# A change to a kernel

A Trainium2 kernel in raw Bass. Each change is traced through the code before it is run; then its result is given, and at the end why.

## The inputs

From the reference program:

~~~python
D_MODEL = 1024
BATCH = 1
SEQ = 512
DEPTH = 2
N_EVEN = (DEPTH + 1) // 2
N_ODD = DEPTH // 2
NORM_EPS = 1e-6
RG_WIDTH = D_MODEL
RG_HEADS = 8
RG_HEAD_DIM = RG_WIDTH // RG_HEADS
RG_CONV = 4
RG_C = 8.0
RG_CONV_LEFT = 2
SC_WIDTH = D_MODEL
SC_CONV = 3
SC_CONV_LEFT = 1
EVEN_IN = 2 * RG_WIDTH + 4 * SC_WIDTH
EVEN_MIX = RG_WIDTH + SC_WIDTH
GLA_HEADS = 4
GLA_KEY = D_MODEL // 2
GLA_VAL = D_MODEL
GLA_DK = GLA_KEY // GLA_HEADS
GLA_DV = GLA_VAL // GLA_HEADS
GLA_RANK = 16
GLA_NORMALIZER = 16.0
GLA_CHUNK = 64
ODD_IN = 2 * GLA_KEY + 2 * GLA_VAL + 2 * GLA_RANK
N_A_LAYERS = DEPTH // 2
N_B_LAYERS = DEPTH - N_A_LAYERS
HEAD_DIM = 64
SB_HEADS = D_MODEL // HEAD_DIM
NSA_HEADS = D_MODEL // HEAD_DIM
NSA_KV_HEADS = 4
NSA_GROUP = NSA_HEADS // NSA_KV_HEADS
N_BRANCHES = 3
ROPE_DIMS = HEAD_DIM // 4
ROPE_THETA = 500000.0
D_FF = -(-8 * D_MODEL // (3 * 256)) * 256
Q_BLOCK = 128
SEL_Q_BLOCK = 64
CMP_BLOCK = 32
CMP_STRIDE = 16
CMP_HIDDEN = 4 * HEAD_DIM
SEL_BLOCK = 64
def setup_inputs(seed=0):
    out = dict(first_inputs(seed))
    for name, value in second_inputs(seed + 1).items():
        if name != "x":
            out[name + "_2"] = value
    return out
def setup_inputs(seed=0):
    import zlib
    import numpy as np
    out = dict(_drawn_inputs(seed))
    spreads = {}
    factors = {'rg_gate_b': 8.0,
     'ffn1_norm_2': 8.0,
     'mix_norm_2': 6.218,
     'ffn2_norm_2': 8.0,
     'kv_norm_2': 8.0,
     'nsa_k_norm_2': 8.0,
     'cmp_pos_k_2': 8.0,
     'cmp_pos_v_2': 36.208,
     'nsa_q_norm_2': 8.0}
    for name, (base, spread) in spreads.items():
        noise = np.random.default_rng([zlib.crc32(name.encode()), seed]).standard_normal(out[name].shape)
        drawn = base * np.exp(spread * noise) if base else spread * noise
        out[name] = __import__('jax').numpy.asarray(drawn.astype(out[name].dtype))
    for name, factor in factors.items():
        out[name] = (out[name] * factor).astype(out[name].dtype)
    return out
~~~

## The kernel

This version passes the check below. Parts that the changes do not touch are left out, as marked.

~~~python
from contextlib import ExitStack
import numpy as np
import concourse.bass as bass
from concourse import mybir
F32 = mybir.dt.float32
BF16 = mybir.dt.bfloat16
F32R = mybir.dt.float32r
U32 = mybir.dt.uint32
ACT = mybir.ActivationFunctionType
ALU = mybir.AluOpType
AX = mybir.AxisListType.X
P = 128
D = 1024
T = 512
DT = D // P
TT = T // P
EPS = 1e-6
RG_HEADS = 8
GLA_HEADS, GLA_DK, GLA_DV, GLA_RANK, GLA_CHUNK = 4, 128, 256, 16, 64
# ... lines 20 to 22 left out
HD = 64
SB_PAIRS = D // (2 * HD)
KV_HEADS = 4
N_CMP = (T - 32) // 16 + 1
NEG = -2.0 ** 100
RING = 4
HALVES = (12, 10)
SLOT = HALVES[0] * P
LOG_SET = "natural_log_exp_and_others"
# ... lines 32 to 45 left out
CONSTS = [
    ("g_even_pre", 8), ("g_even_post", 8), ("g_odd_pre", 8), ("g_odd_post", 8),
    ("g_ffn1_0", 8), ("g_ffn1_1", 8), ("g_mix_0", 8), ("g_mix_1", 8), ("g_ffn2_0", 8), ("g_ffn2_1", 8),
# ... lines 49 to 55 stand in the diff
CONST_AT = {}
_at = 0
# ... lines 58 to 70 left out
updates_done states_done o_done o_scaled o_turned o_wide mix_first
gate_scaled silu_done hidden_wide hidden_high hidden_ready
# ... lines 73 to 79 stand in the diff
           + [(m, k) for m in range(5) for k in (6, 7)] + [(m, k) for m in (5, 6, 7) for k in range(8)])
ODD_BANK = [6, 7, 0, 1, 2, 4, 5, 6]
# ... lines 82 to 86 left out
def build(nc, x_in, consts_in, gates_in, weights, out):
    ctx = ExitStack()
    with ctx:
        sem = {}
# ... lines 91 to 95 left out
        base = (nc.sbuf_base + 31) // 32 * 32
# ... lines 97 to 101 left out
        def at(name, cols, start, dt=F32):
            return nc.alloc_sbuf_tensor_at(name, [P, cols], dt, offset=base + 4 * start)
        def tiled(name, n, cols, start, dt=F32):
            return at(name, n * cols, start, dt)[:, :].rearrange("p (k t) -> p k t", t=cols)
        FREE = 19840
        ARENA = FREE + DT * T + 4 * SLOT
        for name, cols in (("consts", (N_CONSTS + 7) // 8 * 8), ("small", 16), ("masks", 2 * P), ("res", DT * T),
                           ("hi", DT * T), ("ring", RING * SLOT), ("root", T), ("rinv", T), ("acc", T), ("arena", ARENA)):
            put(name, cols)
        ARENA_AT = place["arena"]
        LO_AT = ARENA_AT + FREE
        W_AT = LO_AT + DT * T
        res = tiled("res", DT, T, place["res"])
        hi = tiled("hi", DT, T, place["hi"], F32R)
        lo = tiled("lo", DT, T, LO_AT, F32R)
# ... lines 117 to 122 left out
        root, rinv, acc = (at(name, T, place[name]) for name in ("root", "rinv", "acc"))
        small = at("small", 16, place["small"])
        troot, rtok, rtok2 = (small[:, n * TT:(n + 1) * TT] for n in range(3))
        arena = at("arena", ARENA, ARENA_AT)
# ... lines 127 to 129 left out
        ps = ctx.enter_context(nc.psum_tensor("ps", [P, 8, 512], F32))
        def con(name):
            at, n = CONST_AT[name]
            return consts[:, at:at + n]
        ident, ones = con("ident"), con("ones")
        eps = con("eps")
        class Region:
# ... lines 137 to 139 left out
            def take(self, cols):
                a = self.at
                self.at += cols
                assert self.at <= self.limit, (self.at, self.limit)
                return arena[:, a:a + cols]
# ... lines 145 to 148 left out
        for name, slots, cols in STREAM:
# ... lines 150 to 174 left out
        def square_act(act, s, t, src):
# ... lines 176 to 178 left out
            return nc.scalar.activation(square_bank(s), src, ACT.Square).then_inc(sem["square_ready"], 1)
# ... lines 180 to 203 left out
        def sums_pe(pe, s):
            pe.wait_ge(sem["square_added"], DT * STATS.index(s) + DT)
            if s in TOKENS:
                for t in range(TT):
                    mm = nc.tensor.matmul(ps[:, TOKEN_BANK, 2 * t:2 * t + 2], acc[:, t * P:(t + 1) * P], ones[:, 0:2],
                                          start=True, stop=True)
                mm.then_inc(sem["token_sums"], 1)
            if s in ROWS:
                nc.tensor.matmul(ps[:, SUM_BANK, :], ones, acc[:, :], start=True, stop=True).then_inc(sem["sumsq_ready"], 1)
# ... lines 213 to 232 left out
        def sums_read(pe, s):
            pe.wait_ge(sem["token_root"], TOKENS.index(s) + 1)
            if s in ROWS:
                pe.wait_ge(sem["root_ready"], ROWS.index(s) + 1)
        def split_slot(pool, name, i, j):
            cols = cols_of[name]
            high, low = (out_hi, out_lo) if name == "odd_out" else (w_hi, w_lo)
            pool.wait_ge(landed[j], 16 * i + 16 * (first[name] // RING + 1))
            pool.wait_ge(sem["slots_used"], RING * i + (first[name] + j + 1))
            pool.sem_inc(sem["split_begun"], 1)
            if name == "cmp_w1":
                nc.gpsimd.tensor_copy(w_raw[:, j % 2, 0:cols], ring[:, j, 0:cols]).then_inc(sem["w_ready"], 1)
                return
            nc.gpsimd.tensor_copy(high[:, j % 2, 0:cols], ring[:, j, 0:cols])
            pool.drain()
            nc.gpsimd.tensor_tensor(low[:, j % 2, 0:cols], ring[:, j, 0:cols], high[:, j % 2, 0:cols].bitcast(F32),
                                    ALU.subtract).then_inc(sem["w_ready"], 1)
# ... lines 250 to 254 left out
        def product(bank, j, kt, x_hi, x_lo, wait_tile=None, start=True, stop=True):
            for k in range(kt):
                if wait_tile is not None:
                    wait_tile(k)
                w = slice(k * P, (k + 1) * P)
                nc.tensor.matmul(bank, w_hi[:, j % 2, w], x_hi[:, k, :], start=(start and k == 0), stop=False)
                nc.tensor.matmul(bank, w_hi[:, j % 2, w], x_lo[:, k, :], start=False, stop=False)
                mm = nc.tensor.matmul(bank, w_lo[:, j % 2, w], x_hi[:, k, :], start=False, stop=(stop and k == kt - 1))
            mm.then_inc(sem["slots_used"], 1)
# ... lines 264 to 353 left out
        SB_COLS = [384, 384, 512]
# ... lines 355 to 359 left out
        r.at = (r.at + 7) // 8 * 8
        sp_hi, sp_lo = [], []
        for part in (sp_hi, sp_lo):
            for n, cols in enumerate((384, 384, 384, 512)):
                part.append(tiled(f"sp_{'hi' if part is sp_hi else 'lo'}_{n}", 2, cols, ARENA_AT + r.at, F32R))
# ... lines 365 to 378 left out
        rope = [ksq[:, n // 2, n % 2 * 256:n % 2 * 256 + TT * 64] for n in range(4)]
# ... lines 380 to 386 left out
        kn_row = con("k_norm").rearrange("p (b d) -> p b d", d=HD)
        r = Region(KEPT, FREE)
# ... lines 389 to 401 stand in the diff
        pr = arena[:, FREE:FREE + 8 * T].rearrange("p (b e n) -> p b e n", b=4, e=2)
        rq_c = rq.rearrange("p t (h o) -> p h t o", o=1)
        gts_i = gts.rearrange("p t (i h) -> p t i h", h=16)
        NSA_PARTS = [[(0, 3, 0)], [(0, 0, 384), (0, 2, 0)], [(1, 3, 0)], [(1, 0, 384), (1, 2, 0)], [(0, 1, 0), (1, 1, 256)]]
        NSA_KINDS = len(NSA_PARTS) + 1
        NSA_STEPS = SB_PAIRS * NSA_KINDS
# ... lines 408 to 411 left out
        def _(sp):
            def even_weight(i, s):
                cols = cols_of["even_in"]
                sp.dma_start(ring[:, s % RING, 0:cols], weights["even_in"][12 * i + s]).then_inc(landed[s % RING], 16)
# ... lines 416 to 419 left out
            for k in range(DT):
                sp.dma_start(res[:, k, :], x_in[:, k, :]).then_inc(x_landed[k], 16)
# ... lines 422 to 431 left out
            for name, slots, cols in STREAM:
# ... lines 433 to 442 left out
                with sp.Fori(0, slots // RING) as i:
                    for j in range(RING):
                        sp.wait_ge(sem["w_ready"], RING * i + (first[name] + j + 1))
                        sp.dma_start(ring[:, j, 0:cols], weights[name][RING * i + j]).then_inc(landed[j], 16)
            for t in range(DT):
                sp.wait_ge(sem["res_done"], RES["ffn2_1"] + DT + t + 1)
                sp.dma_start(out[:, t, :], res[:, t, :]).then_inc(sem["out_stored"], 16)
            sp.wait_ge(sem["out_stored"], 16 * DT)
        @block.tensor
        def _(pe):
            pe.sem_inc(sem["slots_used"], 2)
            pe.wait_ge(sem["const_landed"], 16)
            def even_channel(i, jj, c=None):
                x_hi, x_lo = (plain_hi, plain_lo) if c == 0 else (hi, lo)
                for n in range(6):
# ... lines 458 to 461 left out
                    tile_ready = None
                    if n == 0 and c == 0:
                        tile_ready = lambda k: pe.wait_ge(sem["plain_low"], k + 1)
                    if n == 0 and c == 1:
                        tile_ready = lambda k: pe.wait_ge(sem["even_low"], k + 1)
# ... lines 467 to 515 left out
            pe.wait_ge(sem["weights_gained"], 1)
# ... lines 517 to 783 left out
            tile_ready = x_ready(pe, "kv")
# ... lines 785 to 818 left out
            def cmp_rest(j):
# ... lines 820 to 836 left out
                elif j == 3:
# ... lines 838 to 840 left out
                    for pair in range(2):
                        mm = nc.tensor.transpose(ps[:, 6, pair * N_CMP:(pair + 1) * N_CMP],
                                                 kcn[0:N_CMP, pair * P:(pair + 1) * P], ident[0:N_CMP, 0:N_CMP])
                    mm.then_inc(sem["kc_turned"], 1)
# ... lines 845 to 882 stand in the diff
                    for t in range(TT):
                        for e in range(2):
                            rows = slice(64 * e, 64 * e + 64)
                            nc.tensor.matmul(ps[:, slot + e, t * N_CMP:(t + 1) * N_CMP], q_r[rows, p, t * P:(t + 1) * P],
                                             k_c3[rows, p // 2, :], start=(t == 0), stop=False, skip_group_check=True)
                    for e in range(2):
                        mm = nc.tensor.matmul(ps[:, slot + e, 0:TT * N_CMP], ident_1, neg_c_1, start=False, stop=True,
                                              skip_group_check=True)
                else:
                    for i, (br, t, at) in enumerate(NSA_PARTS[kind]):
                        for e in range(2):
                            rows = slice(64 * e, 64 * e + 64)
                            nc.tensor.matmul(ps[:, slot + e, at:at + (t + 1) * P], q_r[rows, p, t * P:(t + 1) * P],
                                             k_sw[rows, p // 2 + 4 * br, 0:(t + 1) * P], start=(i == 0), stop=False,
                                             skip_group_check=True)
                    for br, t, at in NSA_PARTS[kind]:
                        for e in range(2):
                            mm = nc.tensor.matmul(ps[:, slot + e, at + t * P:at + (t + 1) * P], ident_1, causal_1,
                                                  start=False, stop=True, skip_group_check=True)
                mm.then_inc(sem["z2_done"], 1)
# ... lines 903 to 908 stand in the diff
                for e in range(2):
                    for t in range(TT):
                        if kind == NSA_KINDS - 1:
                            mm = nc.tensor.transpose(ps[0:N_CMP, 4 + e, t * P:(t + 1) * P], pr_c[:, e, t, :], ident)
                        else:
                            mm = nc.tensor.transpose(ps[:, 4 + e, t * P:(t + 1) * P], pr[:, s % 4, e, t * P:(t + 1) * P], ident)
                mm.then_inc(sem["turned"], 1)
            def nsa_attend(s):
# ... lines 917 to 922 stand in the diff
                    for e in range(2):
# ... lines 924 to 928 left out
                for br, t, at in NSA_PARTS[kind]:
                    for t2 in range(t + 1):
                        for e in range(2):
                            nc.tensor.matmul(ps[64 * e:64 * e + 64, 6 + p % 2, t * P:(t + 1) * P],
                                             v_sw4[:, t2, p // 2 + 4 * br, :],
# ... lines 934 to 943 stand in the diff
            out_pe(pe, "nsa_out", mix2_hi, mix2_lo, 2 * DT, ("res_done", RES["nsa_out"]))
            ffn_pe("ffn2", 1, 3)
        @block.scalar
        def _(act):
# ... lines 948 to 952 left out
            nc.scalar.activation(lt[:, 1, :], lt[:, 0, :], ACT.Exp, scale=-1.0).then_inc(sem["log_ready"], 1)
# ... lines 954 to 959 left out
            def even_act(i, jj, c=None):
# ... lines 961 to 963 left out
                for n, (dst, func) in enumerate(dsts):
# ... lines 965 to 970 left out
                    if c == 0 and n in (2, 3):
                        for k in range(4 * n - 8, 4 * n - 4):
                            act.wait_ge(sem["even_scaled"], k + 1)
                            nc.scalar.activation(hi[:, k, :], even_tmp[k % 2], ACT.Copy).then_inc(sem["even_high"], 1)
# ... lines 975 to 980 left out
                for d in range(2):
                    nc.scalar.activation(rg[d], ps[:, 4 + 2 * d, :], ACT.Sigmoid, bias=par[:, 2 * d:2 * d + 1])
                    a = nc.scalar.activation(ig[:, d, :], ps[:, 5 + 2 * d, :], ACT.Sigmoid,
                                             bias=par[:, 2 * d + 1:2 * d + 2])
# ... lines 985 to 994 left out
                for d in range(2):
                    act.wait_ge(sem["factor_ready"], 4 * i + (2 * jj + d + 1))
                    nc.scalar.activation(rg[d], tg[d], ACT.Sqrt, scale=-1.0).then_inc(sem["root_b_ready"], 1)
            def y_highs(k0, k1):
                for k in range(k0, k1):
                    x_hi = hi[:, k, :] if k < DT else lo[:, k - DT, :]
                    nc.scalar.activation(x_hi, y_even[:, k, :], ACT.Copy).then_inc(sem["y_high"], 1)
# ... lines 1002 to 1092 left out
            def gla_high(h):
                for e in range(2):
                    act.wait_ge(sem["o_wide"], 2 * h + e + 1)
                    nc.scalar.activation(hi[:, 2 * h + e, :], hn[e], ACT.Copy).then_inc(sem["mix_high"], 1)
# ... lines 1097 to 1163 left out
            for s in range(SB_STEPS + 2):
# ... lines 1165 to 1168 left out
                if s < SB_STEPS:
                    l = lg[:, s % 2, :, 0:SB_COLS[s % 3]]
                    act.drain()
                    nc.scalar.activation(l, l, ACT.Ln, bias=1.0).then_inc(sem["log_done"], 1)
# ... lines 1173 to 1177 left out
            act.wait_ge(sem["slots_used"], used("kv_kv", RING))
# ... lines 1179 to 1185 left out
            nc.scalar.activation(kroot[:, :, :], kss[:, :, :], ACT.Sqrt, bias=eps, scale=1.0 / HD).then_inc(sem["k_roots"], 1)
# ... lines 1187 to 1201 left out
            nc.scalar.activation(hid_c[:, :, :, :], ps[:, 4, 0:496], ACT.Copy).then_inc(sem["cmp_copied"], 1)
            act.wait_ge(sem["cmp_out"], 1)
            nc.scalar.activation(kcsq[0:N_CMP, :], ps[0:N_CMP, 5, 0:256], ACT.Square).then_inc(sem["kc_squares"], 1)
            nc.scalar.activation(v_c[0:N_CMP, :], ps[0:N_CMP, 5, 256:512], ACT.Copy)
            act.wait_ge(sem["kc_sums"], 1)
# ... lines 1207 to 1230 stand in the diff
                if kind == NSA_KINDS - 1:
                    nc.scalar.activation(pr_c[:, :, :, :], pr_c[:, :, :, :], ACT.Exp).then_inc(sem["probs_ready"], 1)
                    return
                if s >= 4:
                    act.wait_ge(sem["turned"], s - 3)
                for i, (br, t, at) in enumerate(NSA_PARTS[kind]):
                    for e in range(2):
                        cols = slice(at, at + (t + 1) * P)
                        nc.scalar.activation(pr[:, s % 4, e, cols], ps[:, slot + e, cols], ACT.Exp,
                                             bias=bias[:, s % 4, i, e:e + 1], scale=rq[:, t, 2 * p + e:2 * p + e + 1],
                                             accum_out=psm[:, s % 4, i, e:e + 1])
                act.drain().then_inc(sem["probs_ready"], 1)
            def nsa_high_half(s):
                rows = N_CMP if s % NSA_KINDS == NSA_KINDS - 1 else P
                act.wait_ge(sem["turned"], s + 1)
                nc.scalar.activation(prt[0:rows, s % 2, 1, :], ps[0:rows, 5, :], ACT.Copy).then_inc(sem["high_half"], 1)
# ... lines 1247 to 1254 stand in the diff
                if 0 <= it - 3 and (it - 3) % NSA_KINDS == NSA_KINDS - 1:
                    nsa_mix_high((it - 3) // NSA_KINDS)
# ... lines 1257 to 1260 left out
        def _(dve):
# ... lines 1262 to 1287 left out
            for k in range(DT):
                dve.wait_ge(sem["plain_high"], k + 1)
                V.scalar_tensor_tensor(plain_lo[:, k, :], res[:, k, :], con("g_even_pre")[:, k:k + 1],
                                       plain_hi[:, k, :].bitcast(F32), ALU.mult, ALU.subtract).then_inc(sem["plain_low"], 1)
# ... lines 1292 to 1593 left out
            V.tensor_copy(neg_tri_r[:, :], con("neg_tri"))
            V.tensor_copy(neg_ones_r[:, :], con("neg_ones")).then_inc(sem["sums_ready"], 1)
            def sb_softplus(s):
                p, x = s // 3, s % 3
                cols = SB_COLS[x]
# ... lines 1599 to 1623 left out
            def add_dve(name, f):
                for t in range(DT):
                    dve.drain()
                    dve.wait_ge(sem["slots_used"], used(name, t + 1))
                    V.tensor_tensor(res[:, t, :], ps[:, 4 + t % RING, :], res[:, t, :], ALU.add).then_inc(sem["res_done"], 1)
# ... lines 1629 to 1648 left out
            def rotate(x, cos, sin, tmp):
                low, high = x[0], x[1]
                a, b, c, d = (t.rearrange("p (h d) -> p h d", d=8) for t in tmp)
                V.tensor_tensor(a, low, cos, ALU.mult)
                V.tensor_tensor(b, high, sin, ALU.mult)
                V.tensor_tensor(c, high, cos, ALU.mult)
                V.tensor_tensor(d, low, sin, ALU.mult)
                dve.drain()
                V.tensor_tensor(low, a, b, ALU.subtract)
                return V.tensor_tensor(high, c, d, ALU.add)
# ... lines 1659 to 1665 left out
            kk4 = kk.rearrange("p t (h d) -> p t h d", d=HD)
# ... lines 1667 to 1670 left out
            for t in range(TT):
                for br in range(2):
                    heads = kk4[:, t, 4 * br:4 * br + 4, :]
# ... lines 1674 to 1680 stand in the diff
            op.then_inc(sem["k_roped"], 1)
            def keys_low(n):
# ... lines 1683 to 1698 left out
            kcn3 = kcn.rearrange("p (h d) -> p h d", d=HD)[0:N_CMP, :, :]
            V.tensor_tensor(kcn3, ps[0:N_CMP, 5, 0:256].rearrange("p (h d) -> p h d", d=HD),
                            kcs.rearrange("p (h o) -> p h o", o=1)[0:N_CMP, :, :].to_broadcast([N_CMP, 4, HD]), ALU.mult)
# ... lines 1702 to 1708 stand in the diff
            def keys_c():
                dve.wait_ge(sem["kc_turned"], 1)
                for pair in range(2):
                    for half in range(2):
                        for e in range(2):
# ... lines 1714 to 1741 stand in the diff
                both = slice(slot, slot + 2)
                dve.wait_ge(sem["z2_done"], s + 1)
                if kind == NSA_KINDS - 1:
# ... lines 1745 to 1747 left out
                    if p > 0:
                        dve.wait_ge(sem["turned"], s + 1 - NSA_KINDS)
# ... lines 1750 to 1753 left out
                                    .to_broadcast([P, 2, TT, N_CMP]), ALU.mult).then_inc(sem["max_ready"], 1)
# ... lines 1755 to 1760 left out
                if len(parts) == 1:
                    scale = nr[:, 3, heads]
                    V.tensor_tensor(bias[:, s % 4, 0, :], zmx[:, s % 4, 0, :], scale, ALU.mult).then_inc(sem["max_ready"], 1)
                elif kind == 4:
                    scale = nr[:, 1:2, heads].to_broadcast([P, 2, 2])
                    V.tensor_tensor(bias[:, s % 4, :, :], zmx[:, s % 4, :, :], scale, ALU.mult).then_inc(sem["max_ready"], 1)
                else:
                    scale = nr[:, 0:3:2, heads]
                    V.tensor_tensor(bias[:, s % 4, :, :], zmx[:, s % 4, :, :], scale, ALU.mult).then_inc(sem["max_ready"], 1)
            def nsa_coef(s):
                p, kind, _ = nsa_step(s)
                heads = slice(2 * p, 2 * p + 2)
                dve.wait_ge(sem["probs_ready"], s + 1)
                if kind == NSA_KINDS - 1:
                    V.tensor_reduce(psm_c[:, :, :], pr_c[:, :, :, :], AX, ALU.add)
                    dve.drain()
                    V.reciprocal(psm_c[:, :, :], psm_c[:, :, :])
                    dve.drain()
                    V.tensor_tensor(coef_c[:, :, :], psm_c[:, :, :], gts[:, :, heads].rearrange("p t e -> p e t"), ALU.mult)\
                        .then_inc(sem["coef_ready"], 1)
                    return
                if len(NSA_PARTS[kind]) == 1:
                    sums, to, gate = psm[:, s % 4, 0, :], coef[:, s % 4, 0, :], gts_i[:, 3, 1 + kind // 2, heads]
                elif kind == 4:
                    sums, to, gate = psm[:, s % 4, :, :], coef[:, s % 4, :, :], gts_i[:, 1, 1:3, heads]
                else:
                    sums, to, gate = psm[:, s % 4, :, :], coef[:, s % 4, :, :], gts_i[:, 0:3:2, 1 + kind // 2, heads]
                V.reciprocal(sums, sums)
                dve.drain()
                V.tensor_tensor(to, sums, gate, ALU.mult).then_inc(sem["coef_ready"], 1)
            def nsa_low_half(s):
                rows = N_CMP if s % NSA_KINDS == NSA_KINDS - 1 else P
                dve.wait_ge(sem["turned"], s + 1)
                V.tensor_copy(prt[0:rows, s % 2, 0, :], ps[0:rows, 4, :]).then_inc(sem["low_half"], 1)
            def nsa_mix_low(p):
# ... lines 1796 to 1802 stand in the diff
                if compressed:
                    nsa_coef(it + 1)
# ... lines 1805 to 1808 left out
                if 0 <= it - 1 < NSA_STEPS and not compressed:
# ... lines 1810 to 1815 stand in the diff
        def _(pool):
# ... lines 1817 to 1826 left out
            split_pool(pool, "odd_out", *(name for name, _, _ in ffn_stream("ffn1", 0)), "sb_q", "sb_k", "sb_v",
                       "sb_out", *(name for name, _, _ in ffn_stream("ffn2", 0)), "kv_c", "kv_kv", "cmp_w1",
# ... lines 1829 to 1843 stand in the diff
                if kind == NSA_KINDS - 1:
                    G.tensor_tensor(pr_c[:, :, :, :], pr_c[:, :, :, :], coef_c.rearrange("p e (t o) -> p e t o", o=1)
                                    .to_broadcast([P, 2, TT, N_CMP]), ALU.mult).then_inc(sem["scaled"], 1)
                    return
                for i, (br, t, at) in enumerate(NSA_PARTS[kind]):
                    for e in range(2):
# ... lines 1850 to 1858 stand in the diff
    k, m = w.shape
    return w.reshape(k // P, P, m // P, P).transpose(2, 1, 0, 3).reshape(m // P, P, k)
def by_columns(w):
    k, m = w.shape
# ... lines 1863 to 1868 stand in the diff
    a, b = np.arange(P)[:, None], np.arange(P)[None, :]
# ... lines 1870 to 1881 stand in the diff
    t["sb_keep"] = (a < b).astype(f)
    t["causal_neg"] = np.where(b > a, NEG, 0.0).astype(f)
    same = a // GLA_CHUNK == b // GLA_CHUNK
    t["gla_keep"] = np.concatenate([np.tile((same & (a <= b)).astype(f), (1, TT)),
                                    np.tile((same & (a >= b)).astype(f), (1, TT))], 1)
    tok = np.arange(T)
# ... lines 1888 to 1890 left out
    def rope(positions):
        ang = positions.astype(f)[None, :] * inv_freq[:, None]
        n = len(positions)
        c, s = np.ones((64, n), f), np.zeros((64, n), f)
# ... lines 1895 to 1903 stand in the diff
    t["neg_c"] = np.where(ends[None, None, :] <= query, 0.0, NEG).astype(f).reshape(P, TT * N_CMP)
# ... lines 1905 to 1907 left out
def kernel(**inputs):
# ... lines 1909 to 1917 left out
        c["g_" + name] = col(v)
# ... lines 1919 to 1926 stand in the diff
    c["w_lr"] = w_odd[:, 3072:3104].reshape(DT, P, 32).transpose(1, 0, 2).reshape(P, 256)
    gate_lr = np.zeros((P, GLA_HEADS, 2, P), np.float32)
    for d in range(2):
        gate_lr[d * GLA_RANK:(d + 1) * GLA_RANK, :, d, :] = a["gla_w_gate_lr"][0, d].reshape(GLA_RANK, GLA_HEADS, P)
# ... lines 1931 to 1937 stand in the diff
    consts = np.concatenate([np.asarray(c[name], np.float32).reshape(P, n) for name, n in CONSTS], 1)
    gates = np.zeros((RG_HEADS, P, GATE_COLS), np.float32)
# ... lines 1940 to 1956 left out
    for which in ("ffn1", "ffn2"):
# ... lines 1958 to 1969 left out
    w["sb_out"] = by_tiles(a["sb_w_out_2"][0])
# ... lines 1971 to 1980 stand in the diff
    arrays = {k: np.ascontiguousarray(v) for k, v in arrays.items()}
# ... lines 1982 to 1988 left out
~~~

## The check

Each version is built for the chip and then run in the instruction-level simulator with its race detector on. The run must end, and the outputs must be finite and agree with the reference within bounds. A version can fail by a data race, a semaphore race, a deadlock, NaN or inf, wrong values, a read of memory that it has not written, or a refusal by the build. The simulator fills memory that was never written with NaN and refuses most reads of bytes that still belong to an earlier tile. The race detector takes semaphore waits and drains, with what follows from them, as order. Queue order serves between TensorE's matmuls and transposes, except in the row-tile case below; on another engine it does not order a compute instruction's write after an earlier compute instruction's read, whatever the distance. It also counts as data races, when nothing orders them, two engines on one PSUM bank and 32-partition quadrant, reads included; two matmuls from different row tiles of one tiling mode into one bank and quadrant; and two Pool instructions in which different Q7 cores both read or both write the same 16 partitions, the cores being counted from each operand's start partition. A wait on an engine's compute instruction covers its earlier compute instructions. Most reads of SBUF or PSUM bytes last written under another tensor's name are refused, padding included.

## Change 1, to the kernel above

~~~diff
--- before.py
+++ after.py
@@ -49,7 +49,7 @@
     ("g_kv", 8), ("lam", 16), ("gla_bias", 8), ("gla_g", 2), ("q_norm", 1), ("k_norm", 192),
     ("pos_k", 16), ("pos_v", 16), ("eps", 1), ("valid", 4), ("ones", 128),
     ("w_lr", 256), ("w_gate_lr", 1024), ("w2_k", 128), ("w2_v", 128), ("w_gates", 384),
-    ("ident", 128), ("halves", 128), ("rot", 128), ("neg_tri", 128), ("neg_ones", 128),
+    ("ident", 128), ("halves", 128), ("neg_tri", 128), ("neg_ones", 128),
     ("sb_neg", 128), ("sb_keep", 128), ("causal_neg", 128), ("gla_keep", 1024), ("chunk_keep", 1024),
     ("cos", 512), ("sin", 512), ("cos_t", 32), ("sin_t", 32), ("cos_c", 8), ("sin_c", 8), ("neg_c", 124),
 ]
@@ -73,7 +73,7 @@
 sb_copies sb_values z_done log_done sp_ready sums_ready later_done w_done pv_done sb_stored
 c_moved xb_ready k_squares k_sums k_roots k_roped k_turned k_low k_high cmp_done cmp_silu cmp_turned cmp_copied cmp_out
 kc_squares kc_sums kc_root kc_roped kc_turned
-gates_mm q_rotated q_copied q_cosines q_turned norms_mm norm_scale norm_root
+gates_mm gates_copied gates_turned gates_taken q_rotated q_copied q_cosines q_shifted norms_mm norms_read norm_scale norm_root
 z2_done max_ready probs_ready coef_ready scaled turned low_half high_half attended mix_high mix_low
 """.split()
 ODD_OUT = ([(m, k) for k in range(6) for m in (0, 1)] + [(m, k) for m in (2, 3, 4) for k in range(6)]
@@ -389,13 +389,18 @@
         q_r = r.tiles(DT)
         mix2_hi = tiled("mix2_hi", DT, T, ARENA_AT + KEPT, F32R)
         mix2_lo = tiled("mix2_lo", DT, T, ARENA_AT + r.at, F32R)
+        GATE_ROWS = 112
+        Q_BANK = [0, 1, 2, 3, 0, 1, 4, 6]
         gq, sq_q, q_t1 = (r.tiles(2) for _ in range(3))
         q_t2 = r.take(T)
-        r.take(T)
+        sin_q = r.take(T)
+        gate_rows = arena[0:GATE_ROWS, r.at:r.at + T]
         prt = r.take(4 * T).rearrange("p (b e n) -> p b e n", b=2, e=2)
         ssq, rq, nr = (r.take(TT * 16).rearrange("p (t h) -> p t h", t=TT) for _ in range(3))
         gts = r.tiles(TT, 48)
-        w_gates = r.take(DT * 48)
+        w_gates = tiled("w_gates_r", DT, GATE_ROWS, ARENA_AT + r.at, F32R)
+        r.take(DT * GATE_ROWS)
+        gate_halves = r.take(48)
         zmx, bias, psm, coef = (r.take(16).rearrange("p (b i e) -> p b i e", b=4, i=2) for _ in range(4))
         zmx_c, psm_c, coef_c = (r.take(8).rearrange("p (e t) -> p e t", e=2) for _ in range(3))
         pr_c = r.take(2 * TT * N_CMP).rearrange("p (e t n) -> p e t n", e=2, t=TT)
@@ -845,38 +850,43 @@
             pe.wait_ge(sem["v_copied"], 5 * TT)
             ffn_pe("ffn1", 1, 2, stats=False, between=cmp_rest)
             tile_ready = x_ready(pe, "mix_1")
-            def q_turn(m):
+            def q_norms(m):
                 pe.wait_ge(sem["q_copied"], m + 1)
-                if m >= 2:
-                    pe.wait_ge(sem["q_rotated"], m - 1)
-                nc.tensor.matmul(ps[:, 4 + m % 2, :], con("rot"), gq[:, m % 2, :], start=True, stop=True)\
-                    .then_inc(sem["q_turned"], 1)
+                if m == 4:
+                    pe.wait_ge(sem["norms_read"], 1)
                 for t in range(TT):
                     mm = nc.tensor.matmul(ps[:, 7, t * 16 + 2 * m:t * 16 + 2 * m + 2], sq_q[:, m % 2, t * P:(t + 1) * P],
                                           con("halves")[:, 0:P:64], start=True, stop=True)
                 mm.then_inc(sem["norms_mm"], 1)
-            for m in range(DT):
-                j = m % RING
-                if m >= RING:
-                    pe.wait_ge(sem["q_copied"], m - RING + 1)
+            def gate_products():
+                pe.wait_ge(sem["weights_gained"], 2)
+                for k in range(DT):
+                    nc.tensor.matmul(ps[0:GATE_ROWS, 5, :], w_gates[:, k, :], hi[:, k, :], start=(k == 0), stop=False,
+                                     skip_group_check=True)
+                    mm = nc.tensor.matmul(ps[0:48, 5, :], w_gates[:, k, 0:48], lo[:, k, :], start=False,
+                                          stop=(k == DT - 1), skip_group_check=True)
+                mm.then_inc(sem["gates_mm"], 1)
+            def gate_turns():
+                pe.wait_ge(sem["gates_copied"], 1)
+                for t in range(TT):
+                    mm = nc.tensor.matmul(ps[:, 4, t * 48:(t + 1) * 48], gate_rows[:, t * P:(t + 1) * P],
+                                          gate_halves[0:GATE_ROWS, :], start=True, stop=True)
+                mm.then_inc(sem["gates_turned"], 1)
+            def q_tile(m):
+                if m in (4, 5):
+                    pe.wait_ge(sem["q_shifted"], m - 3)
+                if m == 6:
+                    pe.wait_ge(sem["gates_taken"], 1)
+                if m == 7:
+                    sums_read(pe, "mix_1")
                 pe.wait_ge(sem["w_ready"], ready("nsa_q", m + 1))
-                product(ps[:, j, :], j, DT, hi, lo, tile_ready if m == 0 else None)
-                if m == 0:
-                    sums_pe(pe, "mix_1")
-                if m > 0:
-                    q_turn(m - 1)
-            sums_read(pe, "mix_1")
-            pe.wait_ge(sem["weights_gained"], 2)
-            for t in range(TT):
-                for k in range(DT):
-                    mm = nc.tensor.matmul(ps[:, 6, t * 48:(t + 1) * 48], res[:, k, t * P:(t + 1) * P],
-                                          w_gates[:, k * 48:(k + 1) * 48], start=(k == 0), stop=(k == DT - 1))
-            mm.then_inc(sem["gates_mm"], 1)
-            q_turn(DT - 1)
+                product(ps[:, Q_BANK[m], :], m % RING, DT, hi, lo, tile_ready if m == 0 else None)
             def nsa_scores(s):
                 p, kind, slot = nsa_step(s)
                 if kind == 0:
                     pe.wait_ge(sem["q_rotated"], p + 1)
+                if s == 0:
+                    pe.wait_ge(sem["q_shifted"], 6)
                 if s >= 2:
                     pe.wait_ge(sem["probs_ready"], s - 1)
                 if kind == NSA_KINDS - 1:
@@ -903,6 +913,8 @@
             def nsa_turn(s):
                 p, kind, _ = nsa_step(s)
                 pe.wait_ge(sem["scaled"], s + 1)
+                if s == 0:
+                    pe.wait_ge(sem["q_shifted"], 7)
                 if s > 0:
                     pe.wait_ge(sem["low_half"], s)
                     pe.wait_ge(sem["high_half"], s)
@@ -917,6 +929,8 @@
                 p, kind, _ = nsa_step(s)
                 pe.wait_ge(sem["low_half"], s + 1)
                 pe.wait_ge(sem["high_half"], s + 1)
+                if kind == 0 and p == 1:
+                    pe.wait_ge(sem["norms_read"], 2)
                 if kind == 0 and p >= 2:
                     pe.wait_ge(sem["mix_low"], 2 * DT + p - 1)
                 if kind == NSA_KINDS - 1:
@@ -934,10 +948,26 @@
                                              prt[:, s % 2, e, at + t2 * P:at + (t2 + 1) * P],
                                              start=first_mm, stop=False, skip_group_check=True)
                         first_mm = False
-            for it in range(-2, NSA_STEPS + 2):
+            for m in range(DT - 1):
+                q_tile(m)
+                if m == 0:
+                    sums_pe(pe, "mix_1")
+                if m > 0:
+                    q_norms(m - 1)
+                if m == 2:
+                    gate_products()
+                if m == 3:
+                    gate_turns()
+            nsa_scores(0)
+            nsa_scores(1)
+            q_tile(DT - 1)
+            q_norms(DT - 2)
+            nsa_scores(2)
+            q_norms(DT - 1)
+            for it in range(1, NSA_STEPS + 2):
                 if it + 2 < NSA_STEPS:
                     nsa_scores(it + 2)
-                if 0 <= it - 1 < NSA_STEPS:
+                if it - 1 < NSA_STEPS:
                     nsa_turn(it - 1)
                 if 0 <= it - 2:
                     nsa_attend(it - 2)
@@ -1207,24 +1237,38 @@
             nc.scalar.activation(kcroot[0:N_CMP, :], kcs[0:N_CMP, :], ACT.Sqrt, bias=eps[0:N_CMP, :], scale=1.0 / HD)\
                 .then_inc(sem["kc_root"], 1)
             ffn_act("ffn1", 1, 2, stats=False, after="mix_1")
-            for m in range(DT):
-                j = m % RING
+            def q_copy(m):
                 act.wait_ge(sem["slots_used"], used("nsa_q", m + 1))
                 if m >= 2:
                     act.wait_ge(sem["q_rotated"], m - 1)
                     act.wait_ge(sem["norms_mm"], m - 1)
-                nc.scalar.activation(gq[:, m % 2, :], ps[:, j, :], ACT.Identity, scale=con("q_norm"))
-                nc.scalar.activation(sq_q[:, m % 2, :], ps[:, j, :], ACT.Square).then_inc(sem["q_copied"], 1)
+                nc.scalar.activation(gq[:, m % 2, :], ps[:, Q_BANK[m], :], ACT.Identity, scale=con("q_norm"))
+                nc.scalar.activation(sq_q[:, m % 2, :], ps[:, Q_BANK[m], :], ACT.Square).then_inc(sem["q_copied"], 1)
+            def q_root(n):
+                act.wait_ge(sem["norms_mm"], 4 * n + 4)
+                for t in range(TT):
+                    op = nc.scalar.activation(ssq[:, t, 8 * n:8 * n + 8], ps[:, 7, t * 16 + 8 * n:t * 16 + 8 * n + 8], ACT.Ln,
+                                              bias=eps, scale=rtok2[:, t:t + 1])
+                op.then_inc(sem["norms_read"], 1)
+                act.drain()
+                nc.scalar.activation(rq[:, :, 8 * n:8 * n + 8], ssq[:, :, 8 * n:8 * n + 8], ACT.Exp, scale=-0.5)\
+                    .then_inc(sem["norm_root"], 1)
+            for m in range(DT - 1):
+                q_copy(m)
                 if m == 0:
                     rinv_act(act, "mix_1")
-            act.wait_ge(sem["norm_scale"], 1)
-            act.wait_ge(sem["gates_mm"], 1)
-            for t in range(TT):
-                nc.scalar.activation(gts[:, t, :], ps[:, 6, t * 48:(t + 1) * 48], ACT.Sigmoid, scale=rtok[:, t:t + 1])
-            act.wait_ge(sem["norms_mm"], DT)
-            for t in range(TT):
-                nc.scalar.activation(ssq[:, t, :], ps[:, 7, t * 16:(t + 1) * 16], ACT.Sqrt, bias=eps, scale=rtok2[:, t:t + 1])
-            act.drain().then_inc(sem["norm_root"], 1)
+                if m == 2:
+                    act.wait_ge(sem["gates_mm"], 1)
+                    nc.scalar.activation(gate_rows, ps[0:GATE_ROWS, 5, :], ACT.Copy).then_inc(sem["gates_copied"], 1)
+                if m == 3:
+                    act.wait_ge(sem["norm_scale"], 1)
+                    act.wait_ge(sem["gates_turned"], 1)
+                    for t in range(TT):
+                        op = nc.scalar.activation(gts[:, t, :], ps[:, 4, t * 48:(t + 1) * 48], ACT.Sigmoid, scale=rtok[:, t:t + 1])
+                    op.then_inc(sem["gates_taken"], 1)
+                if m == 4:
+                    act.preload_act_table_set(LOG_SET)
+                    q_root(0)
             def nsa_probs(s):
                 p, kind, slot = nsa_step(s)
                 act.wait_ge(sem["max_ready"], s + 1)
@@ -1247,8 +1291,13 @@
             def nsa_mix_high(p):
                 act.wait_ge(sem["attended"], p + 1)
                 nc.scalar.activation(mix2_hi[:, p, :], ps[:, 6 + p % 2, :], ACT.Copy).then_inc(sem["mix_high"], 1)
-            for it in range(-2, NSA_STEPS + 3):
-                if 0 <= it - 1 < NSA_STEPS:
+            nsa_probs(0)
+            nsa_probs(1)
+            q_copy(DT - 1)
+            nsa_probs(2)
+            q_root(1)
+            for it in range(1, NSA_STEPS + 3):
+                if it - 1 < NSA_STEPS:
                     nsa_high_half(it - 1)
                 if it + 2 < NSA_STEPS:
                     nsa_probs(it + 2)
@@ -1674,7 +1723,7 @@
                     V.tensor_tensor(heads, heads, kn_row[:, 1 + br:2 + br, :].to_broadcast([P, 4, HD]), ALU.mult)
             dve.drain()
             for t in range(TT):
-                op = rotate([kk4[:, t, :, 8 * n:8 * n + 8] for n in range(2)],
+                op = rotate([kk4[:, t, :, 32 * n:32 * n + 8] for n in range(2)],
                             con("cos_t").rearrange("p (t o d) -> p t o d", o=1, d=8)[:, t, :, :].to_broadcast([P, 8, 8]),
                             con("sin_t").rearrange("p (t o d) -> p t o d", o=1, d=8)[:, t, :, :].to_broadcast([P, 8, 8]),
                             [tmp[:, t * 64:(t + 1) * 64] for tmp in rope])
@@ -1702,7 +1751,7 @@
             dve.drain()
             V.tensor_tensor(kcn3, kcn3, kn_row[0:N_CMP, 0:1, :].to_broadcast([N_CMP, 4, HD]), ALU.mult)
             dve.drain()
-            rotate([kcn3[:, :, 8 * n:8 * n + 8] for n in range(2)],
+            rotate([kcn3[:, :, 32 * n:32 * n + 8] for n in range(2)],
                    con("cos_c").rearrange("p (o d) -> p o d", o=1)[0:N_CMP, :, :].to_broadcast([N_CMP, 4, 8]),
                    con("sin_c").rearrange("p (o d) -> p o d", o=1)[0:N_CMP, :, :].to_broadcast([N_CMP, 4, 8]),
                    [tmp[0:N_CMP, :] for tmp in rope_c]).then_inc(sem["kc_roped"], 1)
@@ -1714,28 +1763,47 @@
                             V.tensor_copy(k_c3[64 * e:64 * e + 64, 2 * pair + half, :],
                                           ps[64 * half:64 * half + 64, 6, pair * N_CMP:(pair + 1) * N_CMP])
             ffn_dve("ffn1", 1, 2, stats=False, after="mix_1", between=keys_c)
-            for k in range(DT):
-                op = V.tensor_scalar(w_gates[:, k * 48:(k + 1) * 48], con("w_gates")[:, k * 48:(k + 1) * 48],
-                                     con("g_mix_1")[:, k:k + 1], None, ALU.mult)
-            op.then_inc(sem["weights_gained"], 1)
+            raw = con("w_gates").rearrange("p (k n) -> p k n", n=48)
+            V.tensor_copy(w_gates[:, :, 0:48], raw)
+            V.tensor_copy(gate_halves[0:64, :], ident[0:64, 0:48])
+            V.tensor_copy(gate_halves[64:128, :], ident[64:128, 64:112])
+            V.tensor_scalar(w_gates[:, :, 48:64], con("halves")[:, 0:128].rearrange("p (k n) -> p k n", n=16), 0.0, None, ALU.mult)
+            V.tensor_scalar(sin_q, con("sin"), con("q_norm"), None, ALU.mult)
+            V.memset(q_t2, 0.0)
+            dve.drain()
+            V.tensor_tensor(w_gates[:, :, 64:112], raw, w_gates[:, :, 0:48].bitcast(F32), ALU.subtract)\
+                .then_inc(sem["weights_gained"], 1)
             rinv_dve(dve, "mix_1")
             V.scalar_tensor_tensor(rtok2, rtok, 1.0 / HD, rtok, ALU.mult, ALU.mult).then_inc(sem["norm_scale"], 1)
-            for m in range(DT):
-                dve.drain()
-                dve.wait_ge(sem["q_turned"], m + 1)
-                V.tensor_tensor(q_t2, ps[:, 4 + m % 2, :], con("sin"), ALU.mult)
+            def q_shift(m, n):
+                row = 32 * n
+                to = slice(row ^ 32, (row ^ 32) + 8)
+                row = slice(row, row + 8)
+                source, sin = (gq[:, m % 2, :], con("sin")) if m == DT - 1 else (ps[:, Q_BANK[m], :], sin_q)
+                return V.tensor_tensor(q_t2[to, :], source[row, :], sin[row, :], ALU.mult)
+            def q_sum(m):
                 dve.drain()
                 dve.wait_ge(sem["q_cosines"], m + 1)
                 V.tensor_tensor(q_r[:, m, :], q_t1[:, m % 2, :], q_t2, ALU.add).then_inc(sem["q_rotated"], 1)
-            dve.wait_ge(sem["norm_root"], 1)
-            V.reciprocal(rq[:, :, :], ssq[:, :, :])
-            for t in range(TT):
-                V.tensor_scalar(gts[:, t, 0:16], gts[:, t, 0:16], con("valid")[:, t:t + 1], None, ALU.mult)
-            dve.drain()
-            for t in range(TT):
-                V.tensor_scalar(nr[:, t, :], rq[:, t, :], rtok[:, t:t + 1], -(HD ** -0.5), ALU.mult, ALU.mult)
-            dve.drain()
-            V.tensor_scalar(rq[:, :, :], nr[:, :, :], -1.0, None, ALU.mult)
+            def q_scales(n):
+                some = slice(8 * n, 8 * n + 8)
+                dve.wait_ge(sem["norm_root"], n + 1)
+                for t in range(TT):
+                    V.tensor_scalar(nr[:, t, some], rq[:, t, some], rtok[:, t:t + 1], -(HD ** -0.5), ALU.mult, ALU.mult)
+                dve.drain()
+                V.tensor_scalar(rq[:, :, some], nr[:, :, some], -1.0, None, ALU.mult)
+            for m in range(DT - 1):
+                dve.drain()
+                dve.wait_ge(sem["q_copied"], m + 1)
+                for n in range(4):
+                    op = q_shift(m, n)
+                op.then_inc(sem["q_shifted"], 1)
+                q_sum(m)
+                if m == 4:
+                    dve.wait_ge(sem["gates_taken"], 1)
+                    for t in range(TT):
+                        V.tensor_scalar(gts[:, t, 0:16], gts[:, t, 0:16], con("valid")[:, t:t + 1], None, ALU.mult)
+                    q_scales(0)
             dve.drain()
             def nsa_maxima(s):
                 p, kind, slot = nsa_step(s)
@@ -1796,7 +1864,12 @@
                 dve.wait_ge(sem["mix_high"], DT + p + 1)
                 V.tensor_tensor(mix2_lo[:, p, :], ps[:, 6 + p % 2, :], mix2_hi[:, p, :].bitcast(F32), ALU.subtract)\
                     .then_inc(sem["mix_low"], 1)
-            for it in range(-2, NSA_STEPS + 4):
+            nsa_maxima(0)
+            nsa_maxima(1)
+            nsa_coef(0)
+            nsa_maxima(2)
+            nsa_coef(1)
+            for it in range(1, NSA_STEPS + 4):
                 compressed = it + 2 < NSA_STEPS and (it + 2) % NSA_KINDS == NSA_KINDS - 1
                 if compressed and it - 1 >= 0:
                     nsa_low_half(it - 1)
@@ -1810,6 +1883,15 @@
                     nsa_low_half(it - 1)
                 if 0 <= it - 4 and (it - 4) % NSA_KINDS == NSA_KINDS - 1:
                     nsa_mix_low((it - 4) // NSA_KINDS)
+                if it == 1:
+                    dve.wait_ge(sem["q_copied"], DT)
+                if it <= 4:
+                    q_shift(DT - 1, it - 1)
+                if it == 5:
+                    q_sum(DT - 1)
+                if it == 6:
+                    q_scales(1)
+                    dve.drain()
             add_dve("nsa_out", "ffn2_1")
             ffn_dve("ffn2", 1, 3)
         @block.gpsimd
@@ -1829,15 +1911,16 @@
                        *(name for name, _, _ in ffn_stream("ffn1", 1)))
             split_slot(pool, "nsa_q", 0, 0)
             split_slot(pool, "nsa_q", 0, 1)
-            for m in range(DT):
-                if m + 2 < DT:
-                    split_slot(pool, "nsa_q", (m + 2) // RING, (m + 2) % RING)
+            def q_cosine(m):
                 pool.wait_ge(sem["q_copied"], m + 1)
                 if m >= 2:
                     pool.wait_ge(sem["q_rotated"], m - 1)
                 G.tensor_tensor(q_t1[:, m % 2, :], gq[:, m % 2, :], con("cos"), ALU.mult).then_inc(sem["q_cosines"], 1)
+            for m in range(DT - 1):
+                if m + 2 < DT:
+                    split_slot(pool, "nsa_q", (m + 2) // RING, (m + 2) % RING)
+                q_cosine(m)
             split_slot(pool, "nsa_out", 0, 0)
-            split_slot(pool, "nsa_out", 0, 1)
             def nsa_scale(s):
                 p, kind, _ = nsa_step(s)
                 pool.wait_ge(sem["coef_ready"], s + 1)
@@ -1850,9 +1933,12 @@
                         part = pr[:, s % 4, e, at:at + (t + 1) * P]
                         op = G.tensor_scalar(part, part, coef[:, s % 4, i, e:e + 1], None, ALU.mult)
                 op.then_inc(sem["scaled"], 1)
-            for s in range(NSA_STEPS):
+            nsa_scale(0)
+            nsa_scale(1)
+            q_cosine(DT - 1)
+            for s in range(2, NSA_STEPS):
                 nsa_scale(s)
-            for n in range(2, DT):
+            for n in range(1, DT):
                 split_slot(pool, "nsa_out", n // RING, n % RING)
             split_pool(pool, *(name for name, _, _ in ffn_stream("ffn2", 1)))
 def by_tiles(w):
@@ -1863,6 +1949,9 @@
     return w.reshape(4, 2, P, m // 512, 512).transpose(3, 0, 2, 1, 4).reshape(m // 128, P, 1024)
 def col(v):
     return v.reshape(-1, P).T
+KEY_ORDER = np.concatenate([np.arange(0, 8), np.arange(16, 40), np.arange(8, 16), np.arange(40, 64)])
+def key_order(w):
+    return w.reshape(w.shape[0], -1, HD)[:, :, KEY_ORDER].reshape(w.shape)
 def tables():
     f = np.float32
     t = {}
@@ -1870,12 +1959,6 @@
     t["ident"] = (a == b).astype(f)
     t["ones"] = np.ones((P, P), f)
     t["halves"] = (a // 64 == b // 64).astype(f)
-    rot = np.zeros((P, P), f)
-    for base in (0, 64):
-        for d in range(8):
-            rot[base + d + 8, base + d] = -1.0
-            rot[base + d, base + d + 8] = 1.0
-    t["rot"] = rot
     t["neg_tri"] = -(a >= b).astype(f)
     t["neg_ones"] = -np.ones((P, P), f)
     t["sb_neg"] = np.where(a >= b, NEG, 0.0).astype(f)
@@ -1895,9 +1978,13 @@
         c[0:8] = c[8:16] = np.cos(ang)
         s[0:8] = s[8:16] = np.sin(ang)
         return np.concatenate([c, c]), np.concatenate([s, s])
-    t["cos"], t["sin"] = rope(tok)
+    cos, sin = rope(tok)
+    turned = np.concatenate([KEY_ORDER, KEY_ORDER + HD])
+    t["cos"], t["sin"] = cos[turned], sin[turned]
+    for row in (HD // 2, HD + HD // 2):
+        t["sin"][row:row + 8] *= -1.0
     ends = np.arange(N_CMP) * 16 + 31
-    t["cos_t"], t["sin_t"] = (v[0:8].T.reshape(TT, P, 8).transpose(1, 0, 2).reshape(P, 32) for v in (t["cos"], t["sin"]))
+    t["cos_t"], t["sin_t"] = (v[0:8].T.reshape(TT, P, 8).transpose(1, 0, 2).reshape(P, 32) for v in (cos, sin))
     c, s = rope(ends)
     t["cos_c"], t["sin_c"] = (np.concatenate([v[0:8].T, np.zeros((P - N_CMP, 8), f)], 0) for v in (c, s))
     query = np.arange(TT)[None, :, None] * P + np.arange(P)[:, None, None]
@@ -1919,8 +2006,8 @@
     c["lam"] = a["rg_lambda"][0].reshape(2, RG_HEADS, P).transpose(2, 1, 0).reshape(P, 16)
     c["gla_bias"] = a["gla_b_gate"][0].reshape(2, GLA_HEADS, P).transpose(2, 1, 0).reshape(P, 8)
     c["gla_g"] = col(a["gla_norm_g"][0])
-    c["q_norm"] = np.tile(a["nsa_q_norm_2"][0], 2).reshape(P, 1)
-    c["k_norm"] = np.broadcast_to(a["nsa_k_norm_2"].reshape(1, 192), (P, 192))
+    c["q_norm"] = np.tile(a["nsa_q_norm_2"][0][KEY_ORDER], 2).reshape(P, 1)
+    c["k_norm"] = np.broadcast_to(key_order(a["nsa_k_norm_2"]).reshape(1, 192), (P, 192))
     c["pos_k"] = a["cmp_pos_k_2"].reshape(16, P).T
     c["pos_v"] = a["cmp_pos_v_2"].reshape(16, P).T
     w_odd = a["odd_w_in"][0]
@@ -1931,7 +2018,7 @@
     for rows in (32, 64):
         gate_lr[rows:rows + 32] = gate_lr[0:32]
     c["w_gate_lr"] = gate_lr.reshape(P, -1)
-    c["w2_k"] = a["cmp_k_w2_2"].reshape(2, P, HD).transpose(1, 0, 2).reshape(P, 128)
+    c["w2_k"] = key_order(a["cmp_k_w2_2"]).reshape(2, P, HD).transpose(1, 0, 2).reshape(P, 128)
     c["w2_v"] = a["cmp_v_w2_2"].reshape(2, P, HD).transpose(1, 0, 2).reshape(P, 128)
     w_nsa = a["nsa_w_in_2"][0]
     c["w_gates"] = w_nsa[:, D:].reshape(DT, P, 48).transpose(1, 0, 2).reshape(P, 384)
@@ -1971,10 +2058,10 @@
     kv = a["nsa_w_kv_2"]
     part = [kv[:, 256 * i:256 * (i + 1)] for i in range(6)]
     w["kv_c"] = by_tiles(np.concatenate([part[0], part[1]], 1))
-    w["kv_kv"] = by_columns(np.concatenate([part[2], part[4], part[3], part[5]], 1))
+    w["kv_kv"] = by_columns(np.concatenate([key_order(part[2]), key_order(part[4]), part[3], part[5]], 1))
     w["cmp_w1"] = np.concatenate([a[n].reshape(4, 4, P, 2, P).transpose(0, 2, 1, 3, 4).reshape(4, P, 1024)
                                   for n in ("cmp_k_w1_2", "cmp_v_w1_2")], 0)
-    w["nsa_q"] = by_tiles(w_nsa[:, 0:D])
+    w["nsa_q"] = by_tiles(key_order(w_nsa[:, 0:D]))
     w["nsa_out"] = by_tiles(a["nsa_w_out_2"][0])
     arrays = {"x": a["x"][0].T.reshape(DT, P, T).transpose(1, 0, 2), "consts": consts, "gates": gates}
     arrays.update(w)
~~~

### Trace

1. The hunks, in order.
- Const list: `rot` dropped (128 columns fewer).
- Semaphores: `gates_copied gates_turned gates_taken q_shifted norms_read` added, `q_turned` replaced.
- Buffers: `Q_BANK`, `sin_q`, `gate_rows` over `prt`, a float32r `w_gates_r` of 8 x 112 columns, `gate_halves`.
- PE: `q_norms`, `gate_products` (bank 5), `gate_turns` (bank 4), `q_tile`; `nsa_scores(0)` and `(1)` now come before `q_tile(7)`, and new waits enter scores, turn and attend.
- ACT: `q_copy`, `q_root` in two halves, gates at m == 2 and 3; `nsa_probs(0)` and `(1)` come before `q_copy(7)`.
- DVE: key rotation at 0 and 32, gate weights split, `q_shift`, `q_sum`, `q_scales`; tile 7 is finished inside the attention loop.
- Pool: `q_cosine(7)` after two scales; one `nsa_out` split moved later.
- Host: `KEY_ORDER` applied to q, k, norms and tables.

2. Host order. `KEY_ORDER` puts old 0..7 at 0..7, 16..39 at 8..31, 8..15 at 32..39 and 40..63 last: 8+24+8+24 = 64. `q_shift` writes rows `row ^ 32` from `source[row] * sin[row]`. Target 0 takes row 32, whose sine is negated by `t["sin"][row:row + 8] *= -1.0`; target 32 takes row 0, positive. That gives low*cos - high*sin and high*cos + low*sin. `cos_t` is taken from the unturned table, so the token-side keys see positive sines. `kv_kv` orders parts 2 and 4 only, and these are keys (3 and 5 are values). The arithmetic agrees.

3. Factor and operands of `q_shift`. PSUM holds q without `q_norm`, and `sin_q` is `sin` times `q_norm`. For m = 7 the source is `gq`, which has `q_norm`, with plain `sin`. Both SBUF inputs of the m = 7 form start at partition 32n, so they share a quadrant. Unshifted rows of `q_t2` are zero from `V.memset(q_t2, 0.0)`, written before the drain. Closed.

4. Gates. Rows 0..47 of bank 5 accumulate W_hi(hi+lo), rows 64..111 hold W_lo hi, and rows 48..63 get zero weights. The first matmul has start and M = 112, so by the Trainium skill's PSUM page its clear covers all four quadrants. The 48-row matmuls then add where bits are set. `gate_halves` rows 0..47 are an identity and rows 64..111 another, so the turn sums the halves. All 112 columns of `w_gates_r` are written under that name (0:48, 48:64, 64:112) before `weights_gained` reaches 2. `gate_rows` shares bytes with `prt`, but `prt` is first written after `turned` >= 1, which PE posts after `gate_turns`. Closed.

5. PSUM reuse by q tiles. `Q_BANK = [0,1,2,3,0,1,4,6]`. Tile 4 waits `q_shifted` >= 1 and tile 5 waits 2; each shift follows `q_copied`, so both readers are done. Tile 6 in bank 4 waits `gates_taken`. `nsa_scores(0)` waits `q_shifted` >= 6, which covers tiles 0 to 5. `nsa_turn(0)` waits 7 for bank 4. Bank 7: `q_norms(4)` waits `norms_read` >= 1, and the attend of p = 1 waits 2. Tile 7 in bank 6 is read only by ACT's `q_copy(7)`, since DVE reads `gq`; `nsa_attend(0)` waits `high_half` >= 1, which ACT issues after it. `SUM_BANK`, `TOKEN_BANK` and the `slot` rule are left out.

6. Is there a cycle? PE: scores(0), scores(1), tile 7, `q_norms(6)`, scores(2). Scores(2) waits `probs_ready` >= 1. ACT: probs(0) needs `max_ready` 1, which needs `z2_done` 1, already posted. `q_copy(7)` needs tile 7, `q_rotated` 6 and `norms_mm` 6. PE's `q_norms(5)` came in its m = 6 trip. DVE's maxima(0) follows tiles 0..6, and `q_sum(6)` needs only `q_cosine(6)`, which Pool issues ahead of its scales. No cycle in the printed lines.

7. What does moving attention ahead of tile 7 do to SBUF? `q_tile(7)` is `product(ps[:, Q_BANK[m], :], m % RING, DT, hi, lo, ...)`, so its matmuls read `lo[:, k, :]` for k = 0..7. `lo = tiled("lo", DT, T, LO_AT, F32R)` with `LO_AT = ARENA_AT + FREE`: arena columns FREE .. FREE+4096. The probabilities are `pr = arena[:, FREE:FREE + 8 * T]`, again arena columns FREE .. FREE+4096. The two are the same bytes. Slot b of `pr` is 1024 columns, that is `lo` tiles 2b and 2b+1.

8. Who writes `pr` first? ACT's `nsa_probs(0)`: kind 0 has parts `[(0, 3, 0)]`, so `cols` is 0:512 and both e = 0 and 1 are written, covering `lo` tiles 0 and 1. `nsa_probs(1)` writes slot 1, `lo` tiles 2 and 3. In the old order every q product, tile 7 included, stood ahead of `nsa_scores(0)` on PE, so `z2_done` >= 1 implied that those reads were over.

9. Does a wait restore that order? `nsa_probs(0)` waits `max_ready` >= 1 only (`s >= 4` is false). Its DVE source waits `z2_done` >= s + 1 = 1, posted by PE at the end of `nsa_scores(0)`, before `nsa_scores(1)` and before `q_tile(7)`. ACT's wait on tile 7, `act.wait_ge(sem["slots_used"], used("nsa_q", m + 1))` in `q_copy(DT - 1)`, stands after both `nsa_probs(0)` and `nsa_probs(1)`. On PE, `q_tile(7)` waits `sums_read` and `w_ready`, neither of which depends on the probabilities. Lines 1755 to 1760 of maxima are left out. A wait there for tile 7 would need a semaphore that PE or ACT raises after it, yet the unchanged code is written for the old order, and every wait that the diff adds is printed.

10. Could the transfer be harmless? PE reads `lo` tile 0 in the second matmul of the product and tile 1 in the fifth, while ACT's exponentials follow one DVE reduction after scores(0). Either order can occur. If ACT is first, tile 7 uses probabilities in place of `lo`, under the arena's name. If PE is first, the write still follows a read that nothing orders before it. Pool's `nsa_scale(0)` and `nsa_scale(1)` write the same bytes too, behind `coef_ready`, equally unordered with tile 7. The Trainium skill's overview calls unsynchronised concurrent access to the same memory a real hazard between engines.

11. Remaining places. `hi` lies outside the arena, so only `lo` is struck. `q_scales(1)` at it = 6 sets heads 8..15 ahead of their first use at p = 4, step 24. `q_rotated` reaches 8 at it = 5, ahead of p = 7. `gq` slot 1 is refilled after `q_rotated` 6. No other fault appears.

12. Weighing. The rotation, gates and PSUM banks close. The `lo` and `pr` overlap stays open: PE reads in `q_tile(7)` against ACT writes in `nsa_probs(0)` and `(1)`, with no chain in either direction on any schedule. A refused read under another name or wrong values depends on timing; the missing order does not. The forecast is a data race in SBUF.

Verdict before the run: it fails with a data race (chance of passing: 6 in 100).

### Result

The version failed with a data race.

~~~text
RaceCondition: Single-core race (core 0)
WRITE(arena_62) without proper synchronization with prior op READ(lo_51) which is PE instruction #9248, but this WRITE is only synchronized with PE instructions through #9238.
Prior Instruction I-8373 :  PE Matmult out=[dt.float32@ps_set+3072:[[4096, 128], [1, 512]]] in=[dt.float32r@lo_51_set:[[4096, 128], [1, 512]], dt.float32r@w_hi_53_set+1536:[[3072, 128], [1, 128]]] start_tensor_calc=False stop_tensor_calc=False tile_size=(128, 128) tile_position=(0, 0) 
Current Instruction I-12047 : ACT Activation wait:S[max_ready]>=1 out=[dt.float32@arena_62_set+19840:[[30080, 128], [1, 512]], dt.float32@arena_62_set+18128:[[30080, 128], [1, 1]]] in=[dt.float32@ps_set:[[4096, 128], [1, 512]], dt.float32@arena_62_set+18112:[[30080, 128], [1, 1]], dt.float32@arena_62_set+16880:[[30080, 128], [1, 1]], 0] func=ActivationFunctionType.Exp 
~~~

## Trying a fix

Steps 7 to 9 found it: READ(lo_51), PE #9248, belongs to `q_tile(7)`; the WRITE at arena_62+19840, which is `FREE`, is `nsa_probs(0)`, whose `max_ready` wait reaches only PE #9238. ACT must wait for tile 7 before both early probabilities; one wait there keeps PE's new order.

~~~diff
--- before.py
+++ after.py
@@ -1292,4 +1292,5 @@
                 act.wait_ge(sem["attended"], p + 1)
                 nc.scalar.activation(mix2_hi[:, p, :], ps[:, 6 + p % 2, :], ACT.Copy).then_inc(sem["mix_high"], 1)
+            act.wait_ge(sem["slots_used"], used("nsa_q", DT))
             nsa_probs(0)
             nsa_probs(1)
~~~

The count is raised by the last matmul of tile 7, so every read of `lo` precedes ACT's writes and Pool's scaling behind them. PE reaches `q_tile(7)` after scores 0 and 1, neither of which needs a probability, so no cycle arises. `q_copy(DT - 1)` already waits for this count. No buffer grows. The remaining risk is a second fault in the later attention steps or in left-out lines, which the first one stopped short of. Chance of passing: 86 in 100.

The patched version passed the check.

The run confirms that the added wait removes the race and that no second fault shows in the simulator; the patched version was not run on a chip. The patch cures the fault: with `pr` left over `lo`, the probabilities of steps 0 and 1 must follow tile 7's reads of `lo` tiles 0 to 3. It gives up the overlap of ACT's first two exponential steps, and of `nsa_scale(0)` behind the first, with `q_tile(7)`. PE's order and DVE's early maxima stay. The printed code shows no other place to mend.

## Why change 1 failed

The deciding rule is in the check and its message: a write on one engine needs a wait that covers another engine's earlier read of the same bytes. In the first kernel all q products stood before the scores on PE, so the count that `nsa_scores(0)` posts also covered the reads of `lo`. The Trainium skill's overview calls unsynchronised concurrent access a real hazard, so a chip could compute tile 7 from probabilities; how often is not run.

The trace in hindsight. The forecast was right. Steps 7 to 9 decided it, and they hold. Step 10 is false on one point: `nsa_scale(1)` is ordered after tile 7, because it waits `coef_ready` >= 2, DVE issues `nsa_coef(1)` after `nsa_maxima(2)`, and that waits `z2_done` >= 3, which PE posts in `nsa_scores(2)` behind `q_tile(7)`. Of the two scales only `nsa_scale(0)` is unordered with tile 7. The forecast does not rest on this point. Step 9 rested partly on left-out lines of the maxima; the message settles that doubt, since it finds ACT's write synchronised with PE only up to an instruction ahead of the read. Step 5 left the `slot` rule, `SUM_BANK` and `TOKEN_BANK` open; the patched version keeps those lines, so the simulator accepts them, with no word on a chip.

To carry over. When a matmul is moved behind the first steps of the next phase on PE, list every buffer that it still reads or writes, and check whether the next phase's first accesses on other engines touch the same bytes, with at least one of the two a write, behind a wait whose count is now posted ahead of the matmul.
